# A change to a kernel

A Trainium2 kernel in Tile. Each change is traced through the code before it is run; then its result is given, and at the end why.

## The inputs

From the reference program:

~~~python
D_MODEL = 1024
BATCH = 1
SEQ = 256
DEPTH = 2
N_HEADS_MLA = 8
MLA_QK_NOPE = 64
MLA_QK_ROPE = 32
MLA_V = 64
MLA_Q_RANK = 768
MLA_KV_RANK = 256
MLA_QK = MLA_QK_NOPE + MLA_QK_ROPE
N_HEADS_SB = 8
SB_HEAD = 64
N_HEADS_MOBA = 8
MOBA_HEAD = 64
MOBA_BLOCK = 256
MOBA_TOPK = 3
MOBA_Q_CHUNK = 32
Q_BLOCK = 128
ROPE_THETA = 500000.0
PARTIAL_ROPE_DIM = MOBA_HEAD // 4
D_FF = 4 * D_MODEL
N_BRANCH = 3
EPS = 1e-6
NEG_INF = -1e30
W_MLA = N_HEADS_MLA * MLA_V
W_SB = N_HEADS_SB * SB_HEAD
W_MOBA = N_HEADS_MOBA * MOBA_HEAD
IN_SPLITS = (MLA_Q_RANK, MLA_KV_RANK, MLA_QK_ROPE, 3 * W_SB, 3 * W_MOBA, N_BRANCH * D_MODEL)
D_IN = sum(IN_SPLITS)
SPLIT_POINTS = [int(v) for v in np.cumsum(IN_SPLITS)[:-1]]
HEAD_DIM = 64
FOX_HEADS = 4
NSA_HEADS = 8
NSA_KV_GROUPS = 2
DIL_HEADS = 4
MIX_WIDTH = (FOX_HEADS + NSA_HEADS + DIL_HEADS) * HEAD_DIM
DIL_PATTERNS = ((128, 1), (512, 4), (2048, 16))
ROPE_DIM = HEAD_DIM // 4
CMP_BLOCK = 32
CMP_STRIDE = 16
CMP_HIDDEN = 4 * HEAD_DIM
def setup_inputs(seed=0):
    out = dict(first_inputs(seed))
    for name, value in second_inputs(seed + 1).items():
        if name != "x":
            out[name + "_2"] = value
    return out
def setup_inputs(seed=0):
    import zlib
    import numpy as np
    out = dict(_drawn_inputs(seed))
    spreads = {}
    factors = {'norm1_g': 4.941,
     'norm2_g': 2.817,
     'q_norm_g': 8.0,
     'kv_norm_g': 8.0,
     'b_nsa_gate_2': 22.605,
     'cmp_pos_k_2': 8.0,
     'conv_b_2': 5.143}
    for name, (base, spread) in spreads.items():
        noise = np.random.default_rng([zlib.crc32(name.encode()), seed]).standard_normal(out[name].shape)
        drawn = base * np.exp(spread * noise) if base else spread * noise
        out[name] = __import__('jax').numpy.asarray(drawn.astype(out[name].dtype))
    for name, factor in factors.items():
        out[name] = (out[name] * factor).astype(out[name].dtype)
    return out
~~~

## The kernel

This version passes the check below. Parts that the changes do not touch are left out, as marked.

~~~python
import math
import numpy as np
import concourse.bass as bass
import concourse.tile as tile
from concourse import mybir
F32 = mybir.dt.float32
I32 = mybir.dt.int32
R = mybir.dt.float32r
AF = mybir.ActivationFunctionType
OP = mybir.AluOpType
AX = mybir.AxisListType.X
P = 128
S = 256
D = 1024
# ... lines 15 to 18 left out
def shape_consts():
# ... lines 20 to 46 left out
    first, second = np.concatenate([inv32, inv16] * 2), np.concatenate([inv16] * 2)
# ... lines 48 to 59 left out
class Net:
    def __init__(self, tc, ctx, T, out):
        self.tc, self.nc, self.T, self.out = tc, tc.nc, T, out
        pool = lambda **k: ctx.enter_context(tc.tile_pool(**k))
        self.cp = pool(name="cp", bufs=1)
# ... lines 65 to 83 stand in the diff
        return self.nc.scalar.activation(out, in_, func, **k)
    def tt(self, out, a, b, op):
        return self.nc.vector.tensor_tensor(out, a, b, op=op)
    def ts(self, out, a, s1, op0, s2=None, op1=None):
        if op1 is None:
            return self.nc.vector.tensor_scalar(out, a, s1, None, op0=op0)
        return self.nc.vector.tensor_scalar(out, a, s1, s2, op0=op0, op1=op1)
    def stt(self, out, a, s, b, op0, op1):
        return self.nc.vector.scalar_tensor_tensor(out, a, s, b, op0=op0, op1=op1)
    def mm(self, out, l, r, start, stop):
        self.nc.tensor.matmul(out, l, r, start=start, stop=stop)
    def split(self, H, L, src):
        self.act(H, src)
        self.tt(L, src, H.bitcast(F32), OP.subtract)
    def wload(self, parts, kc, n):
        raw = self.wp.tile([P, kc, n], F32, name=self.nm("wr"), tag="wr", bufs=3)
# ... lines 100 to 129 stand in the diff
        for k0 in range(0, K, step):
            kc = min(step, K - k0)
            w = self.weights(W, k0, kc, c0, n)
            for t in range(2):
                for k in range(kc):
# ... lines 135 to 147 stand in the diff
        cst = cp.tile([P, CONST_W], F32, name="cst", tag="cst")
# ... lines 149 to 151 left out
        self.eps = cp.tile([P, 1], F32, name="eps", tag="eps")
        nc.vector.memset(self.eps, EPS)
        self.one = cp.tile([P, 1], F32, name="one", tag="one")
# ... lines 155 to 160 left out
    def columns(self):
        T, nc = self.T, self.nc
        self.col = {}
        for tag, names in (("col0", ("norm1_g", "norm2_g", "b_ada")),
                           ("col1", ("q_norm_g", "kv_norm_g", "attn_pre_norm_2", "ffn_pre_norm_2"))):
            st = self.g2((P, P))
            at, spans = 0, []
            for n in names:
                m = T[n].shape[0] * T[n].shape[1] // P
# ... lines 170 to 176 stand in the diff
            for n, a, m in spans:
                self.col[n] = [col[:, a + l * m // 2:a + (l + 1) * m // 2] for l in range(2)]
    def rope_tables(self):
        nc, cp = self.nc, self.cp
# ... lines 181 to 183 left out
        for at, n, i0, pos in ((0, 48, 0, "positions"), (96, 16, 48, "positions_2")):
            pi = self.t("posi", [P, 2], I32, 2)
# ... lines 186 to 221 left out
        for name, at, step, s0, c0, half in (("rt0", 0, 48, 0, 24, 16), ("rt1", 0, 48, 16, 40, 8), ("rt2", 96, 16, 0, 8, 8)):
            CS = cp.tile([P, 2, half], F32, name=name + "c", tag=name + "c")
            SN = cp.tile([P, 2, 2, half], F32, name=name + "s", tag=name + "s")
# ... lines 225 to 229 left out
        self.rope_mla, self.rope_mb, self.rope_2 = tabs
    def rope(self, x1, x2, g, tab, t):
        CS, SN, half = tab
        cos = CS[:, t, None, :].to_broadcast([P, g, half])
        nsn = SN[:, t, None, 0, :].to_broadcast([P, g, half])
        sn = SN[:, t, None, 1, :].to_broadcast([P, g, half])
        a = self.t("ropea", [P, g, half], F32, 1)
        b = self.t("ropeb", [P, g, half], F32, 1)
        self.tt(a, x2, nsn, OP.mult)
        self.tt(b, x1, sn, OP.mult)
        self.tt(x1, x1, cos, OP.mult)
        self.tt(x2, x2, cos, OP.mult)
        self.tt(x1, x1, a, OP.add)
        self.tt(x2, x2, b, OP.add)
    def bcast(self, src, n, tag="mod", bufs=2):
        b = (self.b if tag == "bcs" else self.t)(tag, [P, n], F32, bufs)
        self.nc.gpsimd.dma_start(b, src[None, :].to_broadcast([P, n]))
        return b
    def rstd(self, parts, width, junk):
# ... lines 249 to 257 left out
        self.stt(ss[:, 5:6], r, ss[:, 4:5], r, OP.mult, OP.mult)
        self.ts(ss[:, 5:6], ss[:, 5:6], -0.5, OP.mult, 1.5, OP.add)
        self.tt(ss[:, 6:7], ss[:, 5:6], r, OP.mult)
        return ss[:, 6:7]
    def to_hT(self, H, L, src, t, gain, shift=None):
# ... lines 263 to 269 stand in the diff
            for i in range(a, b):
                o, p = h[:, i - a, :], ps[:, (i - a) * P:(i - a + 1) * P]
                g = gain[:, i:i + 1]
                if i % 2:
                    if shift is None:
# ... lines 275 to 281 left out
            sl = (slice(None), slice(a, b), slice(t * P, (t + 1) * P))
            self.split(H[sl], L[sl], h[:, 0:b - a, :])
    def norm_hT(self, gain, shift=None):
        H = self.t("hTh", [P, 8, S], R, 1)
        L = self.t("hTl", [P, 8, S], R, 1)
        for t in range(2):
            xn = self.t("xn", [P, D], F32, 2)
            r = self.rstd([self.x[t]], D, [xn])
            self.ts(xn, self.x[t], r, OP.mult)
# ... lines 291 to 297 stand in the diff
        st = self.t("st", [P, 8], F32, 4)
        sl = (slice(0, P), slice(P, 3 * P))
        for i in range(2):
            self.nc.vector.tensor_tensor_reduce(out=s[:, sl[i]], in0=ps[:, sl[i]], in1=mask[:, sl[i]], scale=1.0,
                                                scalar=3.0e38, op0=OP.add, op1=OP.min, accum_out=st[:, i:i + 1])
        for i in range(2):
            self.act(s[:, sl[i]], s[:, sl[i]], AF.Exp, scale=-1.0, bias=st[:, i:i + 1], accum_out=st[:, 2 + i:3 + i])
        if guard:
            self.ts(st[:, 2:4], st[:, 2:4], 1e-30, OP.max)
        self.nc.vector.reciprocal(st[:, 4:6], st[:, 2:4])
        if rscale is not None:
# ... lines 309 to 315 stand in the diff
        self.act(pT, pt[:, :3 * P])
        return pT
    def av(self, out, v, pT, first, last):
        self.mm(out, v(0), pT[:, 0:S], first, False)
# ... lines 320 to 326 stand in the diff
                pT = self.softmax_heads(qT, kT, mask, rs, guard)
                self.av(o, v, pT, i == 0, i == len(branches) - 1)
        self.split(H[:, chunk, :], L[:, chunk, :], ps[:, 0:S])
    def new_oT(self, n=4):
        return self.b("oTh", [P, n, S], R, 2), self.b("oTl", [P, n, S], R, 2)
    def transpose_rows(self, dst, src, t, scale=None):
# ... lines 333 to 339 stand in the diff
                self.act(dst[i][:, t * P:(t + 1) * P], ps[:, (i - a) * P:(i - a + 1) * P], scale=1.0 if scale is None else scale)
    def c_act(self):
        nc = self.nc
        c8 = self.g2((8, P))
        nc.scalar.dma_start(c8, self.T["c"].rearrange("o (k p) -> (o k) p", p=P))
        e = self.g2((8, P))
        self.act(e, c8, AF.Exp, scale=-1.0)
# ... lines 347 to 386 stand in the diff
            tmp = self.g2()
            self.tt(tmp, acc[h], gate[:, sl], OP.mult)
# ... lines 389 to 395 stand in the diff
        self.tt(zm, ps[:, :3 * P], c["zmask"], OP.add)
        e = self.g2((P, 3 * P))
        self.act(e, zm, AF.Abs)
# ... lines 399 to 405 stand in the diff
        self.tt(zm, zm, rp[:, :3 * P], OP.subtract)
# ... lines 407 to 427 stand in the diff
            else:
                self.tt(e, o, e, OP.mult)
# ... lines 430 to 481 stand in the diff
        for t in range(2):
            xn = self.t("xn", [P, D], F32, 2)
            r = self.rstd([lat[t][:, 0:768]], 768, [xn[:, 0:768]])
            r2 = self.rstd([lat[t][:, 768:1024]], 256, [xn[:, 768:1024]])
            self.ts(xn[:, 0:768], lat[t][:, 0:768], r, OP.mult)
            self.ts(xn[:, 768:1024], lat[t][:, 768:1024], r2, OP.mult)
# ... lines 488 to 495 stand in the diff
                row = self.g2()
# ... lines 497 to 503 stand in the diff
                         pt[0:96, :].rearrange("p (k c) -> p k c", c=P), scale=-1.0 / math.sqrt(96.0))
            self.rows_product(latT, 0, 6, T["w_uq"][l], 384 * part, 384, evac)
        for part in range(2):
            def evac(t, ps, part=part):
                row = self.g2()
                pv = ps.rearrange("p (g d) -> p g d", d=P)
                rv = row[:, 0:384].rearrange("p (g d) -> p g d", d=96)
# ... lines 511 to 562 stand in the diff
            junk = self.t("xn", [P, D], F32, 2)
            r = self.rstd([self.x[t]], D, [junk])
            self.stt(self.x[t], self.x[t], r, g, OP.mult, OP.mult)
    def post_norm(self, acc, g):
        for t in range(2):
            junk = self.t("xn", [P, D], F32, 2)
            r = self.rstd(acc[t], D, [junk[:, 0:512], junk[:, 512:1024]])
            for h in range(2):
                sl = slice(h * 512, (h + 1) * 512)
                tmp = self.g2()
                self.stt(tmp, acc[t][h], r, g[:, sl], OP.mult, OP.mult)
# ... lines 574 to 580 stand in the diff
        k2 = self.b("k2T", [P, 2, S], F32, 1)
        pv = ps.rearrange("p (g c) -> p g c", g=2)
        nc.vector.tensor_copy(k2[0:64], pv[0:64])
        nc.vector.tensor_copy(k2[64:128, :, 0:S - 1], pv[64:128, :, 1:S])
# ... lines 585 to 591 stand in the diff
        win = self.b("win", [P, 16, 32], F32, 1)
        nc.vector.memset(win, 0.0)
        for g in range(2):
            src = k2[:, g, 0:240].rearrange("p (n j) -> p j n", j=16)
            for j0, src in ((0, k2[:, g, 0:240]), (8, k2[:, g, 16:256])):
                sv = src.rearrange("p (n j a) -> p j n a", j=8, a=2)[:, :, :, 0]
                self.tt(win[:, j0:j0 + 8, g * 16:g * 16 + 15], sv,
                        posT[:, j0:j0 + 8, None].to_broadcast([P, 8, 15]), OP.add)
# ... lines 600 to 606 stand in the diff
                j = 8 * u + k
                self.mm(hp[0:32, 0:256], wh[:, j, :], w[k][0], j == 0, False)
                self.mm(hp[0:32, 0:256], wh[:, j, :], w[k][1], False, False)
                self.mm(hp[0:32, 0:256], wl[:, j, :], w[k][0], False, j == 15)
        nc.vector.tensor_copy(win_out, hp[0:32, 0:256])
    def nsa_compressed(self, l, rows_k, rows_v):
        nc, T = self.nc, self.T
# ... lines 614 to 616 left out
        u = self.b("gu", [64, 256], F32, 1)
# ... lines 618 to 629 stand in the diff
        nc.vector.tensor_copy(hT, ps[:, 0:P].rearrange("p (c n) -> p c n", c=2))
        hV = self.b("hidV", [P, 2, P], F32, 1)
        for c in range(2):
            nc.vector.tensor_copy(hV[:, c, :].rearrange("p (i m) -> p i m", i=4),
                                  hT[:, c, None, 32:64].to_broadcast([P, 4, 32]))
        w2 = self.b("w2", [P, 2, 2, 64], F32, 1)
        nc.gpsimd.dma_start(w2[:, 0], T["cmp_w2_k_2"][l].rearrange("(c p) d -> p c d", p=P))
# ... lines 637 to 649 stand in the diff
        self.tt(vb, vp[:, None, 0:64].to_broadcast([P, 8, 64]), self.c["hblk"][:, :, None].to_broadcast([P, 8, 64]), OP.mult)
        return kc, vb
# ... lines 652 to 660 stand in the diff
        gates = self.b("gates", [P, 2, 24], F32, 1)
        kcr, vcr = [None, None], [None, None]
        def evac_q(t, ps):
            row = self.g2()
            self.act(row.rearrange("p (i g d) -> p g i d", i=4, g=2), ps.rearrange("p (g i d) -> p g i d", g=2, i=4))
            rv = row.rearrange("p (g d) -> p g d", d=64)
            self.rope(rv[:, :, 0:8], rv[:, :, 8:16], 8, tab, t)
            self.transpose_rows([nq[:, i, :] for i in range(4)], row, t, -0.125)
        def evac_kv(t, ps):
            kr = self.b("kcr", [P, 2, 2, 64], F32, 2)
            vr = self.b("vcr", [P, 2, 2, 64], F32, 2)
            row = self.g2()
            self.act(row[:, 0:512], ps)
            rv = row.rearrange("p (g d) -> p g d", d=64)
# ... lines 675 to 683 left out
        def evac_w(t, ps):
            row = self.g2()
            self.act(row[:, 0:280], ps)
            rv = row[:, 0:128].rearrange("p (g d) -> p g d", d=64)
# ... lines 688 to 691 left out
            self.tt(gt, row[:, 256:280], bg, OP.add)
            self.act(gt, gt, AF.Exp, scale=-1.0)
            self.ts(gt, gt, 1.0, OP.add)
            nc.vector.reciprocal(gt, gt)
# ... lines 696 to 704 stand in the diff
        sc = self.b("sc", [P, 2, 8, 16], F32, 1)
# ... lines 706 to 716 left out
        self.act(sc, sc, AF.Exp, scale=-1.0)
# ... lines 718 to 723 left out
        for t in range(2):
            self.tt(rd[:, t].rearrange("p (i g) -> p i g", g=2), rd[:, t].rearrange("p (i g) -> p i g", g=2),
# ... lines 726 to 738 stand in the diff
                h = 4 * j + i
                self.mm(o, vb[:, 2 * i + j, :], pcT, True, False)
                for b in range(2):
                    gs = gates.rearrange("p t (h b) -> p t h b", b=3)[:, :, h, 1 + b]
# ... lines 743 to 753 stand in the diff
            self.act(v_n[:, t, 256:512], ps[:, 0:256])
            self.tt(lf[:, t, :], ps[:, 256:260], bf, OP.add)
        self.rows_product(hT, 0, 8, W, 512, 260, evac_f)
# ... lines 757 to 759 left out
        self.act(la, la, AF.Exp, scale=-1.0)
# ... lines 761 to 773 stand in the diff
                h, r = 2 * i + j, slice(64 * j, 64 * j + 64)
# ... lines 775 to 780 stand in the diff
            rv = row.rearrange("p (g d) -> p g d", d=64)
            self.rope(rv[:, :, 0:8], rv[:, :, 8:16], 8, tab, t)
            self.transpose_rows([fqk[:, 4 + i, :] for i in range(2)], row[:, 0:256], t, -0.125)
# ... lines 784 to 794 stand in the diff
            a = order[n]
            if 2 <= a < 6:
                parts = [(slice(64 * j, 64 * j + 64),
                          Wo[256 + 256 * j + 64 * (a - 2):256 + 256 * j + 64 * a, :].rearrange("(k p) c -> p k c", p=64))
                         for j in range(2)]
# ... lines 800 to 810 stand in the diff
            if half == 0:
                nc.gpsimd.dma_start(cr, T["conv_w_2"][l, 0:2].rearrange("j (c p) -> (j c) p", p=P))
# ... lines 813 to 824 stand in the diff
                u = ps[:, m * S:(m + 1) * S]
                ch = chunk + m
                self.act(d, u, AF.Identity, scale=cw[:, 2, ch:ch + 1], bias=cw[:, 3, ch:ch + 1])
                self.stt(d[:, 1:S], u[:, 0:S - 1], cw[:, 1, ch:ch + 1], d[:, 1:S], OP.mult, OP.add)
                self.stt(d[:, 2:S], u[:, 0:S - 2], cw[:, 0, ch:ch + 1], d[:, 2:S], OP.mult, OP.add)
# ... lines 830 to 852 stand in the diff
            self.nc.sync.dma_start(self.out[0, t * P:(t + 1) * P, :], self.x[t])
def network(tc, T, out, layers1=(0, 1), final=True, layers2=(0, 1)):
    from contextlib import ExitStack
    with ExitStack() as ctx:
        n = Net(tc, ctx, T, out)
        n.setup()
        if layers1:
# ... lines 860 to 869 stand in the diff
        with tc.tile_pool(name="b2", bufs=1) as n.bp:
# ... lines 871 to 883 left out
    arrays, T = {}, {}
# ... lines 885 to 887 left out
        T[name] = nc.dram_tensor(f"in_{name}_dram", a.shape, mybir.dt.from_np(a.dtype), kind="ExternalInput").ap()
# ... lines 889 to 896 left out
~~~

## The check

Each version is built for the chip and then run in the instruction-level simulator with its race detector on. The run must end, and the outputs must be finite and agree with the reference within bounds. A version can fail by a data race, a semaphore race, a deadlock, NaN or inf, wrong values, a read of memory that it has not written, or a refusal by the build. The simulator fills memory that was never written with NaN and refuses most reads of bytes that still belong to an earlier tile. Tile gives a tile its slot at its first write; tiles of one tag take their slots in the order in which the code first writes them, while other ready work may be reordered; a deadlock over slots is found when the kernel is built. The race detector takes semaphore waits and drains, with what follows from them, as order. Queue order serves between TensorE's matmuls and transposes, except in the row-tile case below; on another engine it does not order a compute instruction's write after an earlier compute instruction's read, whatever the distance. It also counts as data races, when nothing orders them, two engines on one PSUM bank and 32-partition quadrant, reads included; two matmuls from different row tiles of one tiling mode into one bank and quadrant; and two Pool instructions in which different Q7 cores both read or both write the same 16 partitions, the cores being counted from each operand's start partition. A wait on an engine's compute instruction covers its earlier compute instructions. Most reads of SBUF or PSUM bytes last written under another tensor's name are refused, padding included.

## Change 1, to the kernel above

~~~diff
--- before.py
+++ after.py
@@ -65,19 +65,22 @@
         self.wp = pool(name="wp", bufs=3)
         self.sp = pool(name="sp", bufs=2)
         self.bp = None
+        self.phase = "init"
+        self.nw = 4
+        self.mods, self.todo = {}, []
         self.pp = pool(name="pp", bufs=4, space=bass.MemoryType.PSUM)
         self.n = 0
     def nm(self, s):
         self.n += 1
-        return f"{s}_{self.n}"
+        return f"{s}.{self.phase}_{self.n}"
     def t(self, tag, shape, dt=F32, bufs=2):
         return self.sp.tile(list(shape), dt, name=self.nm(tag), tag=tag, bufs=bufs)
     def b(self, tag, shape, dt=F32, bufs=1):
         return self.bp.tile(list(shape), dt, name=self.nm(tag), tag=tag, bufs=bufs)
     def g2(self, shape=(P, 512), dt=F32):
         return self.sp.tile(list(shape), dt, name=self.nm("g2"), tag="g2", bufs=8)
-    def ps(self):
-        return self.pp.tile([P, 512], F32, name=self.nm("ps"), tag="ps", bufs=4)
+    def at(self):
+        return self.pp.tile([P, 512], F32, name=self.nm("at"), tag="at", bufs=4)
     def acc(self):
         return self.pp.tile([P, 512], F32, name=self.nm("acc"), tag="acc", bufs=4)
     def act(self, out, in_, func=AF.Copy, **k):
@@ -100,30 +103,36 @@
         for sl, ap in parts:
             self.nc.sync.dma_start(raw[sl], ap)
         return raw
+    def granule(self, raw):
+        shape = [P] + list(raw.shape[1:])
+        H = self.wp.tile(shape, R, name=self.nm("wh"), tag="wh", bufs=self.nw)
+        L = self.wp.tile(shape, R, name=self.nm("wl"), tag="wl", bufs=self.nw)
+        self.split(H, L, raw)
+        return H, L
     def wsplit(self, raw, kc, n):
         out = []
         step = max(1, 1024 // n)
         for a in range(0, kc, step):
             m = min(step, kc - a)
-            H = self.wp.tile([P, m, n], R, name=self.nm("wh"), tag="wh", bufs=4)
-            L = self.wp.tile([P, m, n], R, name=self.nm("wl"), tag="wl", bufs=4)
-            self.split(H, L, raw[:, a:a + m, :])
+            H, L = self.granule(raw[:, a:a + m, :])
             out += [(H[:, i, :], L[:, i, :]) for i in range(m)]
         return out
+    def piece(self, W, k0, kc, c0, n):
+        src = W[k0 * P:(k0 + kc) * P, c0:c0 + n].rearrange("(k p) c -> p k c", p=P)
+        return self.wload([(slice(0, P), src)], kc, n)
     def weights(self, W, k0, kc, c0, n):
-        src = W[k0 * P:(k0 + kc) * P, c0:c0 + n].rearrange("(k p) c -> p k c", p=P)
-        return self.wsplit(self.wload([(slice(0, P), src)], kc, n), kc, n)
+        return self.wsplit(self.piece(W, k0, kc, c0, n), kc, n)
     def mm3_rows(self, out, x, xk, w, wk, n, t, first, last, c0=0):
         xs = slice(t * P, (t + 1) * P)
         (xh, xl), (wh, wl) = x, w[wk]
         self.mm(out, xh[:, xk, xs], wh[:, c0:c0 + n], first, False)
         self.mm(out, xh[:, xk, xs], wl[:, c0:c0 + n], False, False)
         self.mm(out, xl[:, xk, xs], wh[:, c0:c0 + n], False, last)
-    def mm3_cols(self, out, x, xk, w, wk, c0, first, last):
-        (xh, xl), (wh, wl) = x, w[wk]
-        self.mm(out, wh[:, c0:c0 + P], xh[:, xk, :], first, False)
-        self.mm(out, wh[:, c0:c0 + P], xl[:, xk, :], False, False)
-        self.mm(out, wl[:, c0:c0 + P], xh[:, xk, :], False, last)
+    def mm3_cols(self, out, x, xk, w, wk, first, last):
+        (xh, xl), (wh, wl) = x, w
+        self.mm(out, wh[:, wk, :], xh[:, xk, :], first, False)
+        self.mm(out, wh[:, wk, :], xl[:, xk, :], False, False)
+        self.mm(out, wl[:, wk, :], xh[:, xk, :], False, last)
     def rows_product(self, x, x0, K, W, c0, n, evac):
         step = 4 if n > 256 else 8
         ps = [self.acc() for _ in range(2)]
@@ -135,13 +144,21 @@
                     self.mm3_rows(ps[t][:, :n], x, x0 + k0 + k, w, k, n, t, k0 + k == 0, k0 + k == K - 1)
         for t in range(2):
             evac(t, ps[t][:, :n])
-    def cols_product(self, x, W, c0, evac, psum=None):
-        w = self.weights(W, 0, 8, c0, 256)
+    def cols_product(self, x, K, W, c0, psum=None):
+        raw = self.piece(W, 0, K, c0, 256)
         ps = (psum or self.acc)()
         for m in range(2):
-            for k in range(8):
-                self.mm3_cols(ps[:, m * S:(m + 1) * S], x, k, w, k, m * P, k == 0, k == 7)
-        evac(ps)
+            w = self.granule(raw[:, :, m * P:(m + 1) * P])
+            for k in range(K):
+                self.mm3_cols(ps[:, m * S:(m + 1) * S], x, k, w, k, k == 0, k == K - 1)
+        return ps
+    def out_product(self, acc, x, xk, w, first, last):
+        for k in range(len(w)):
+            for t in range(2):
+                for h in range(2):
+                    self.mm3_rows(acc[t][h], x, xk + k, w, k, 512, t, first and k == 0, last and k == len(w) - 1, h * 512)
+    def new_acc(self):
+        return [[self.acc() for _ in range(2)] for _ in range(2)]
     def setup(self):
         nc, cp = self.nc, self.cp
         nc.scalar.preload_act_table_set("natural_log_exp_and_others")
@@ -170,7 +187,7 @@
                 nc.gpsimd.dma_start(st[at:at + m, :], T[n].rearrange("l (k p) -> (l k) p", p=P))
                 spans.append((n, at, m))
                 at += m
-            ps = self.ps()
+            ps = self.at()
             nc.tensor.transpose(ps[:, 0:at], st[0:at, :], self.ident[0:at, 0:at])
             col = self.cp.tile([P, at], F32, name=tag, tag=tag)
             nc.vector.tensor_copy(col, ps[:, 0:at])
@@ -263,7 +280,7 @@
         n = src.shape[1] // P
         for a in range(0, n, 4):
             b = min(n, a + 4)
-            ps = self.ps()
+            ps = self.at()
             h = self.g2((P, 4, P))
             for i in range(a, b):
                 self.nc.tensor.transpose(ps[:, (i - a) * P:(i - a + 1) * P], src[:, i * P:(i + 1) * P], self.ident)
@@ -291,7 +308,7 @@
             self.to_hT(H, L, xn, t, gain, shift)
         return H, L
     def softmax_heads(self, qT, kT, mask, rscale=None, guard=False):
-        ps = self.ps()
+        ps = self.at()
         self.mm(ps[:, 0:P], qT[:, 0:P], kT[:, 0:P], True, True)
         self.mm(ps[:, P:3 * P], qT[:, P:S], kT, True, True)
         s = self.t("s", [P, 3 * P], F32, 3)
@@ -309,7 +326,7 @@
             self.tt(st[:, 4:6], st[:, 4:6], rscale, OP.mult)
         for i in range(2):
             self.ts(s[:, sl[i]], s[:, sl[i]], st[:, 4 + i:5 + i], OP.mult)
-        pt = self.ps()
+        pt = self.at()
         for i in range(3):
             self.nc.tensor.transpose(pt[:, i * P:(i + 1) * P], s[:, i * P:(i + 1) * P], self.ident)
         pT = self.t("pT", [P, 3 * P], F32, 2)
@@ -320,7 +337,7 @@
         self.mm(out[:, P:S], v(1), pT[:, S:3 * P], False, last)
     def attend(self, heads, oT, chunk):
         H, L = oT
-        ps = self.ps()
+        ps = self.at()
         for j, branches in enumerate(heads):
             o = ps[64 * j:64 * j + 64, 0:S]
             for i, (qT, kT, mask, v, rs, guard) in enumerate(branches):
@@ -333,7 +350,7 @@
         n = len(dst)
         for a in range(0, n, 4):
             b = min(n, a + 4)
-            ps = self.ps()
+            ps = self.acc()
             for i in range(a, b):
                 self.nc.tensor.transpose(ps[:, (i - a) * P:(i - a + 1) * P], src[:, i * P:(i + 1) * P], self.ident)
             for i in range(a, b):
@@ -347,40 +364,40 @@
         self.ts(e, e, 1.0, OP.add)
         nc.vector.reciprocal(e, e)
         self.tt(c8, c8, e, OP.mult)
-        ps = self.ps()
+        ps = self.at()
         nc.tensor.transpose(ps[:, 0:8], c8, self.ident[0:8, 0:8])
         crep = self.cp.tile([P, 8, 32], F32, name="crep", tag="crep")
         nc.vector.memset(crep, 0.0)
         nc.vector.tensor_copy(crep[:, :, 0], ps[:, 0:8])
         self.crep = crep
-    def ada(self, l, j, rows=False):
-        W = self.T["w_ada"][l]
-        out = self.bcast(self.T["b_ada"][l, j * D:(j + 1) * D], D) if rows else self.t("modc", [P, 8], F32, 8)
-        for h in range(2):
+    def want(self, l, j, rows=False, gain=None):
+        T, cell = self.T, {}
+        def half(h):
+            if not cell:
+                cell["o"] = self.bcast(T["b_ada"][l, j * D:(j + 1) * D], D) if rows else self.t("modc", [P, 8], F32, 8)
+                self.mods[l, j] = cell["o"]
+            out = cell["o"]
             c0 = j * D + h * 512
-            ps = self.ps()
+            ps = self.acc()
             for k0 in (0, 4):
-                src = W[k0 * P:(k0 + 4) * P, c0:c0 + 512].rearrange("(k p) c -> p k c", p=P)
-                raw = self.wload([(slice(0, P), src)], 4, 512)
+                raw = self.piece(T["w_ada"][l], k0, 4, c0, 512)
                 for g in range(4):
                     self.mm(ps[32 * g:32 * g + 32, :], self.crep[:, k0 + g, :], raw[:, g, :], k0 == 0, k0 == 4)
             part = self.g2()
             self.act(part, ps)
-            o = self.ps()
+            o = self.acc()
             if rows:
                 self.mm(o, self.c["quad"], part, True, True)
                 sl = slice(h * 512, (h + 1) * 512)
                 self.tt(out[:, sl], out[:, sl], o, OP.add)
-            else:
-                for i in range(4):
-                    self.mm(o[:, i:i + 1], part[:, i * P:(i + 1) * P], self.c["quad"][:, 0:1], True, True)
-                at = 8 * j + 4 * h
-                self.tt(out[:, 4 * h:4 * h + 4], o[:, 0:4], self.col["b_ada"][l][:, at:at + 4], OP.add)
-        return out
-    def ada_gain(self, l, j, gain):
-        s = self.ada(l, j)
-        self.stt(s, s, 1.0, gain, OP.add, OP.mult)
-        return s
+                return
+            for i in range(4):
+                self.mm(o[:, i:i + 1], part[:, i * P:(i + 1) * P], self.c["quad"][:, 0:1], True, True)
+            at, sl = 8 * j + 4 * h, slice(4 * h, 4 * h + 4)
+            self.tt(out[:, sl], o[:, 0:4], self.col["b_ada"][l][:, at:at + 4], OP.add)
+            if gain is not None:
+                self.stt(out[:, sl], out[:, sl], 1.0, self.col[gain][l][:, sl], OP.add, OP.mult)
+        self.todo += [lambda: half(0), lambda: half(1)]
     def residual_gate(self, t, acc, gate):
         for h in range(2):
             sl = slice(h * 512, (h + 1) * 512)
@@ -389,7 +406,7 @@
             self.tt(self.x[t][:, sl], self.x[t][:, sl], tmp, OP.add)
     def stick_head(self, qT, kT, v, out):
         c = self.c
-        ps = self.ps()
+        ps = self.at()
         self.mm(ps[:, 0:S], kT[:, 0:P], qT, True, True)
         self.mm(ps[:, S:3 * P], kT[:, P:S], qT[:, P:S], True, True)
         zm = self.t("s", [P, 3 * P], F32, 3)
@@ -399,7 +416,7 @@
         self.act(e, e, AF.Exp, scale=-1.0)
         self.act(e, e, AF.Ln, bias=self.one)
         self.stt(e, zm, 0.0, e, OP.max, OP.add)
-        rp = self.ps()
+        rp = self.at()
         self.mm(rp[:, 0:S], c["tri"], e[:, 0:S], True, False)
         self.mm(rp[:, P:S], c["upper"][:, P:S], e[:, S:3 * P], False, True)
         self.mm(rp[:, S:3 * P], c["tri"], e[:, S:3 * P], True, True)
@@ -407,21 +424,12 @@
         aT = self.t("pT", [P, 3 * P], F32, 2)
         self.act(aT, zm, AF.Exp)
         self.av(out, v, aT, True, True)
-    def branch_merge(self, l, hT, gc, oT, W, merged, first, on_pair=None):
+    def branch_merge(self, l, hT, gc, oT, W, merged, first, psum, on_pair=None):
         for i in range(4):
-            z = []
-            self.cols_product(hT, self.T["w_in"][l], gc + i * 256, z.append, self.ps)
-            z = z[0]
+            z = self.cols_product(hT, 8, self.T["w_in"][l], gc + i * 256, psum)
             e = self.g2()
-            self.act(e, z, AF.Exp, scale=-1.0)
-            self.ts(e, e, 1e18, OP.min)
-            self.act(e, e, AF.Ln, bias=self.one)
-            self.act(e, e, AF.Exp, scale=-1.0)
-            w = self.weights(W, 0, 4, i * 256, 256)
-            o = self.ps()
-            for m in range(2):
-                for k in range(4):
-                    self.mm3_cols(o[:, m * S:(m + 1) * S], oT, k, w, k, m * P, k == 0, k == 3)
+            self.sigmoid(e, z)
+            o = self.cols_product(oT, 4, W, i * 256, psum)
             dst = merged[:, 2 * i:2 * i + 2, :].rearrange("p a b -> p (a b)")
             if first:
                 self.tt(dst, o, e, OP.mult)
@@ -430,52 +438,38 @@
                 self.tt(dst, dst, e, OP.add)
             if on_pair is not None:
                 on_pair(i, dst)
-    def block1_layer(self, l):
+    def sigmoid(self, e, z):
+        self.act(e, z, AF.Exp, scale=-1.0)
+        self.ts(e, e, 1e18, OP.min)
+        self.act(e, e, AF.Ln, bias=self.one[0:e.shape[0]])
+        self.act(e, e, AF.Exp, scale=-1.0)
+    def fill(self, n=1):
+        for _ in range(n):
+            if self.todo:
+                ph, self.phase = self.phase, "ada"
+                self.todo.pop(0)()
+                self.phase = ph
+    def block1_layer(self, l, bp):
         nc, T = self.nc, self.T
+        self.bp = bp
         W = T["w_in"][l]
-        B1 = self.ada(l, 0)
-        A1 = self.ada_gain(l, 1, self.col["norm1_g"][l])
+        B1, A1 = self.mods[l, 0], self.mods[l, 1]
+        self.phase = "n1"
         hT = self.norm_hT(A1, B1)
         vt = lambda: self.b("v", [P, 2, 512], F32, 3)
-        qk = self.b("qkT", [P, 8, S], F32, self.nqk)
-        for i in range(4):
-            def evac(ps, i=i):
-                d = qk[:, 2 * i:2 * i + 2, :].rearrange("p a b -> p (a b)")
-                self.act(d, ps, scale=0.125 if i < 2 else 1.0)
-            self.cols_product(hT, W, 1056 + i * 256, evac)
-        v_sb = vt()
-        self.rows_product(hT, 0, 8, W, 2080, 512, lambda t, ps: self.act(v_sb[:, t, :], ps))
-        o_sb = self.new_oT()
-        for i in range(4):
-            ps = self.ps()
-            for j in range(2):
-                h, r = 2 * i + j, slice(64 * j, 64 * j + 64)
-                self.stick_head(qk[r, i, :], qk[r, 4 + i, :], lambda t, h=h: v_sb[:, t, h * 64:h * 64 + 64], ps[r, 0:S])
-            self.split(o_sb[0][:, i, :], o_sb[1][:, i, :], ps[:, 0:S])
-        qkm = self.b("qkT", [P, 8, S], F32, self.nqk)
-        for part in range(2):
-            def evac(t, ps, part=part):
-                row = self.g2()
-                self.act(row, ps)
-                rv = row.rearrange("p (g d) -> p g d", d=64)
-                self.rope(rv[:, :, 0:8], rv[:, :, 8:16], 8, self.rope_mb, t)
-                self.transpose_rows([qkm[:, 4 * part + i, :] for i in range(4)], row, t, -0.125 if part == 0 else None)
-            self.rows_product(hT, 0, 8, W, 2592 + 512 * part, 512, evac)
-        v_mb = vt()
-        self.rows_product(hT, 0, 8, W, 3616, 512, lambda t, ps: self.act(v_mb[:, t, :], ps))
-        o_mb = self.new_oT()
-        cm = self.c["cmask"]
-        for i in range(4):
-            self.attend([[(qkm[64 * j:64 * j + 64, i, :], qkm[64 * j:64 * j + 64, 4 + i, :], cm,
-                           lambda t, h=2 * i + j: v_mb[:, t, h * 64:h * 64 + 64], None, False)] for j in range(2)], o_mb, i)
-        merged = self.b("merged", [P, 8, S], F32, 1)
-        self.branch_merge(l, hT, 5152, o_sb, T["w_o_sb"][l], merged, True)
+        self.want(l, 2, True)
+        self.want(l, 3)
+        self.want(l, 4, gain="norm2_g")
+        if l == 0:
+            self.want(1, 0)
+            self.want(1, 1, gain="norm1_g")
+        self.phase = "lap"
         lat = [self.b("lat", [P, 1056], F32, 2) for _ in range(2)]
         for i in range(3):
             self.rows_product(hT, 0, 8, W, i * 352, 352,
                               lambda t, ps, i=i: self.act(lat[t][:, i * 352:(i + 1) * 352], ps))
-        lh = self.b("qkT", [P, 8, S], R, self.nqk)
-        ll = self.b("qkT", [P, 8, S], R, self.nqk)
+        lh = self.b("qkT", [P, 8, S], R, 4)
+        ll = self.b("qkT", [P, 8, S], R, 4)
         gq = self.b("gq", [P, 8], F32, 2)
         nc.vector.tensor_copy(gq[:, 0:6], self.col["q_norm_g"][l])
         nc.vector.tensor_copy(gq[:, 6:8], self.col["kv_norm_g"][l])
@@ -488,8 +482,18 @@
             self.to_hT(lh, ll, xn, t, gq)
             self.rope(lat[t][:, None, 1024:1040], lat[t][:, None, 1040:1056], 1, self.rope_mla, t)
         latT = (lh, ll)
-        qT = self.b("qkT", [P, 8, S], F32, self.nqk)
-        kT = self.b("qkT", [P, 8, S], F32, self.nqk)
+        self.phase = "sbp"
+        v_sb = vt()
+        self.rows_product(hT, 0, 8, W, 2080, 512, lambda t, ps: self.act(v_sb[:, t, :], ps))
+        self.fill()
+        qk = self.b("qkT", [P, 8, S], F32, 4)
+        for i in range(4):
+            ps = self.cols_product(hT, 8, W, 1056 + i * 256)
+            self.act(qk[:, 2 * i:2 * i + 2, :].rearrange("p a b -> p (a b)"), ps, scale=0.125 if i < 2 else 1.0)
+        self.fill()
+        self.phase = "lap"
+        qT = self.b("qkT", [P, 8, S], F32, 4)
+        kT = self.b("qkT", [P, 8, S], F32, 4)
         v_la = vt()
         for part in range(2):
             def evac(t, ps, part=part):
@@ -497,7 +501,7 @@
                 self.act(row[:, 0:384], ps)
                 rv = row[:, 0:384].rearrange("p (g d) -> p g d", d=96)
                 self.rope(rv[:, :, 64:80], rv[:, :, 80:96], 4, self.rope_mla, t)
-                pt = self.ps()
+                pt = self.acc()
                 for i in range(4):
                     nc.tensor.transpose(pt[0:96, i * P:(i + 1) * P], rv[:, i, :], self.ident)
                 self.act(qT[0:96, 4 * part:4 * part + 4, t * P:(t + 1) * P],
@@ -511,52 +515,83 @@
                 self.act(rv[:, :, 0:64], pv[:, :, 0:64])
                 nc.vector.tensor_copy(rv[:, :, 64:96], lat[t][:, None, 1024:1056].to_broadcast([P, 4, 32]))
                 self.act(v_la[:, t, 256 * part:256 * part + 256].rearrange("p (g d) -> p g d", d=64), pv[:, :, 64:128])
-                pt = self.ps()
+                pt = self.acc()
                 for i in range(4):
                     nc.tensor.transpose(pt[0:96, i * P:(i + 1) * P], rv[:, i, :], self.ident)
                 self.act(kT[0:96, 4 * part:4 * part + 4, t * P:(t + 1) * P],
                          pt[0:96, :].rearrange("p (k c) -> p k c", c=P))
             self.rows_product(latT, 6, 2, T["w_ukv"][l], 512 * part, 512, evac)
+        self.phase = "sba"
+        o_sb = self.new_oT()
+        for i in range(4):
+            ps = self.at()
+            for j in range(2):
+                h, r = 2 * i + j, slice(64 * j, 64 * j + 64)
+                self.stick_head(qk[r, i, :], qk[r, 4 + i, :], lambda t, h=h: v_sb[:, t, h * 64:h * 64 + 64], ps[r, 0:S])
+            self.split(o_sb[0][:, i, :], o_sb[1][:, i, :], ps[:, 0:S])
+        self.phase = "mbp"
+        v_mb = vt()
+        self.rows_product(hT, 0, 8, W, 3616, 512, lambda t, ps: self.act(v_mb[:, t, :], ps))
+        self.fill()
+        qkm = self.b("qkT", [P, 8, S], F32, 4)
+        for part in range(2):
+            def evac(t, ps, part=part):
+                row = self.g2()
+                self.act(row, ps)
+                rv = row.rearrange("p (g d) -> p g d", d=64)
+                self.rope(rv[:, :, 0:8], rv[:, :, 8:16], 8, self.rope_mb, t)
+                self.transpose_rows([qkm[:, 4 * part + i, :] for i in range(4)], row, t, -0.125 if part == 0 else None)
+            self.rows_product(hT, 0, 8, W, 2592 + 512 * part, 512, evac)
+            self.fill()
+        cm = self.c["cmask"]
+        self.phase = "laa"
         o_la = self.new_oT()
         for i in range(4):
             self.attend([[(qT[0:96, 2 * i + j, :], kT[0:96, 2 * i + j, :], cm,
                            lambda t, h=2 * i + j: v_la[:, t, h * 64:h * 64 + 64], None, False)] for j in range(2)], o_la, i)
-        self.branch_merge(l, hT, 6176, o_mb, T["w_o_moba"][l], merged, False)
-        gate1 = self.ada(l, 2, True)
-        B2 = self.ada(l, 3)
-        A2 = self.ada_gain(l, 4, self.col["norm2_g"][l])
-        acc = [[self.acc() for _ in range(2)] for _ in range(2)]
+        self.phase = "mg1"
+        merged = self.b("merged", [P, 8, S], F32, 1)
+        self.branch_merge(l, hT, 5152, o_sb, T["w_o_sb"][l], merged, True, self.acc)
+        self.fill(2)
+        self.phase = "mba"
+        o_mb = self.new_oT()
+        for i in range(4):
+            self.attend([[(qkm[64 * j:64 * j + 64, i, :], qkm[64 * j:64 * j + 64, 4 + i, :], cm,
+                           lambda t, h=2 * i + j: v_mb[:, t, h * 64:h * 64 + 64], None, False)] for j in range(2)], o_mb, i)
+        self.phase = "mg2"
+        self.branch_merge(l, hT, 4128, o_la, T["w_o_mla"][l], merged, False, self.acc)
+        self.fill(20)
+        self.phase = "wout"
+        gate1 = self.mods[l, 2]
+        acc = self.new_acc()
         def out_pair(i, dst):
             mh = self.g2((P, 2, S), R)
             ml = self.g2((P, 2, S), R)
             self.split(mh.rearrange("p a b -> p (a b)"), ml.rearrange("p a b -> p (a b)"), dst)
-            w = self.weights(T["w_out"][l], 2 * i, 2, 0, D)
-            for t in range(2):
-                for k in range(2):
-                    for h in range(2):
-                        self.mm3_rows(acc[t][h], (mh, ml), k, w, k, 512, t, i == 0 and k == 0, i == 3 and k == 1, h * 512)
-        self.branch_merge(l, hT, 4128, o_la, T["w_o_mla"][l], merged, False, out_pair)
+            self.out_product(acc, (mh, ml), 0, self.weights(T["w_out"][l], 2 * i, 2, 0, D), i == 0, i == 3)
+        self.branch_merge(l, hT, 6176, o_mb, T["w_o_moba"][l], merged, False, self.at, out_pair)
         for t in range(2):
             self.residual_gate(t, acc[t], gate1)
-        gate2 = self.ada(l, 5, True)
-        hT = self.norm_hT(A2, B2)
-        acc = [[self.acc() for _ in range(2)] for _ in range(2)]
+    def block1_ffn(self, l):
+        T = self.T
+        self.want(l, 5, True)
+        self.phase = "n2"
+        hT = self.norm_hT(self.mods[l, 4], self.mods[l, 3])
+        self.phase = "ff"
+        acc = self.new_acc()
         for i in range(16):
-            z = []
-            self.cols_product(hT, T["w_ff1"][l], i * 256, z.append, self.ps)
+            z = self.cols_product(hT, 8, T["w_ff1"][l], i * 256, self.at)
             u = self.g2()
-            self.act(u, z[0], AF.Relu)
+            self.act(u, z, AF.Relu)
             self.tt(u, u, u, OP.mult)
             fh = self.g2((P, 2, S), R)
             fl = self.g2((P, 2, S), R)
             self.split(fh.rearrange("p a b -> p (a b)"), fl.rearrange("p a b -> p (a b)"), u)
-            w = self.weights(T["w_ff2"][l], 2 * i, 2, 0, D)
-            for t in range(2):
-                for k in range(2):
-                    for h in range(2):
-                        self.mm3_rows(acc[t][h], (fh, fl), k, w, k, 512, t, i == 0 and k == 0, i == 15 and k == 1, h * 512)
-        for t in range(2):
-            self.residual_gate(t, acc[t], gate2)
+            self.out_product(acc, (fh, fl), 0, self.weights(T["w_ff2"][l], 2 * i, 2, 0, D), i == 0, i == 15)
+            if i in (4, 8):
+                self.fill()
+        for t in range(2):
+            self.residual_gate(t, acc[t], self.mods[l, 5])
     def final_norm(self):
         g = self.bcast(self.T["final_norm_g"], D)
         for t in range(2):
@@ -574,7 +609,7 @@
                 self.tt(self.x[t][:, sl], self.x[t][:, sl], tmp, OP.add)
     def compress(self, l, kv, row, pos, w1, win_out):
         nc = self.nc
-        ps = self.ps()
+        ps = self.at()
         for g in range(2):
             for t in range(2):
                 nc.tensor.transpose(ps[:, g * S + t * P:g * S + (t + 1) * P], row[t][:, g * P:(g + 1) * P], self.ident)
@@ -585,7 +620,7 @@
         nc.vector.memset(k2[64:128, :, S - 1:S], 0.0)
         posr = self.b("posr", [16, P], F32, 1)
         nc.gpsimd.dma_start(posr, pos.rearrange("(j a) d -> j (a d)", a=2))
-        pp = self.ps()
+        pp = self.at()
         nc.tensor.transpose(pp[:, 0:16], posr, self.ident[0:16, 0:16])
         posT = self.b("posT", [P, 16], F32, 1)
         nc.vector.tensor_copy(posT, pp[:, 0:16])
@@ -600,7 +635,7 @@
         wh = self.b("winh", [P, 16, 32], R, 1)
         wl = self.b("winl", [P, 16, 32], R, 1)
         self.split(wh, wl, win)
-        hp = self.ps()
+        hp = self.at()
         for u in range(2):
             w = self.weights(w1, 8 * u, 8, 0, 256)
             for k in range(8):
@@ -618,12 +653,10 @@
         self.tt(u, hid, hid, OP.mult)
         self.ts(u, u, 0.044715, OP.mult, 1.0, OP.add)
         self.tt(u, u, hid, OP.mult)
-        self.act(u, u, AF.Exp, scale=-2.0 * math.sqrt(2.0 / math.pi))
-        self.ts(u, u, 1e18, OP.min)
-        self.act(u, u, AF.Ln, bias=self.one[0:64])
-        self.act(u, u, AF.Exp, scale=-1.0)
+        self.ts(u, u, 2.0 * math.sqrt(2.0 / math.pi), OP.mult)
+        self.sigmoid(u, u)
         self.tt(hid, hid, u, OP.mult)
-        ps = self.ps()
+        ps = self.at()
         for c in range(2):
             nc.tensor.transpose(ps[:, c * 64:c * 64 + 64], hid[:, c * P:(c + 1) * P], self.ident[0:64, 0:64])
         hT = self.b("hidT", [P, 2, 64], F32, 1)
@@ -637,13 +670,13 @@
         nc.gpsimd.dma_start(w2[:, 1], T["cmp_w2_v_2"][l].rearrange("(c p) d -> p c d", p=P))
         kc = self.b("kcb", [P, 32], F32, 1)
         nc.vector.memset(kc, 0.0)
-        kp = self.ps()
+        kp = self.at()
         for g in range(2):
             o = kp[64 * g:64 * g + 64, 0:16]
             for c in range(2):
                 self.mm(o, w2[:, 0, c, :], hT[:, c, 16 * g:16 * g + 16], c == 0, c == 1)
             nc.vector.tensor_copy(kc[64 * g:64 * g + 64, 16 * g:16 * g + 16], o)
-        vp = self.ps()
+        vp = self.at()
         for c in range(2):
             self.mm(vp[:, 0:64], hV[:, c, :], w2[:, 1, c, :], c == 0, c == 1)
         vb = self.b("vcb", [P, 8, 64], F32, 1)
@@ -652,9 +685,11 @@
     def block2_layer(self, l):
         nc, T = self.nc, self.T
         W = T["w_in_2"][l]
+        self.phase = "n3"
         hT = self.norm_hT(self.col["attn_pre_norm_2"][l])
         c = self.c
         tab = self.rope_2
+        self.phase = "nsp"
         nq = self.b("qkT", [P, 8, S], F32, self.nqk)
         v_n = self.b("v", [P, 2, 512], F32, 2)
         v_d = self.b("v", [P, 2, 512], F32, 2)
@@ -696,9 +731,10 @@
         self.rows_product(hT, 0, 8, W, 772, 512, evac_q)
         self.rows_product(hT, 0, 8, W, 1284, 512, evac_kv)
         self.rows_product(hT, 0, 8, W, 1796, 280, evac_w)
+        self.phase = "nsc"
         mix = self.b("mixh", [P, 8, S], R, 1), self.b("mixl", [P, 8, S], R, 1)
         kc, vb = self.nsa_compressed(l, kcr, vcr)
-        sp = self.ps()
+        sp = self.at()
         for t in range(2):
             for i in range(4):
                 self.mm(sp[:, t * P + i * 32:t * P + i * 32 + 32], nq[:, i, t * P:(t + 1) * P], kc, True, True)
@@ -726,13 +762,14 @@
                     gv[:, t, :, :, 0], OP.mult)
         self.tt(sc.rearrange("p t h n -> p (t h) n"), sc.rearrange("p t h n -> p (t h) n"),
                 rd.rearrange("p t h -> p (t h)")[:, :, None].to_broadcast([P, 16, 16]), OP.mult)
-        pp = self.ps()
+        pp = self.at()
         for t in range(2):
             nc.tensor.transpose(pp[:, t * P:(t + 1) * P], sc[:, t].rearrange("p h n -> p (h n)"), self.ident)
         pcT = self.b("pcT", [P, S], F32, 1)
         self.act(pcT, pp[:, 0:S])
+        self.phase = "nsa"
         for i in range(4):
-            ps = self.ps()
+            ps = self.at()
             for j in range(2):
                 o = ps[64 * j:64 * j + 64, 0:S]
                 r = slice(64 * j, 64 * j + 64)
@@ -743,11 +780,11 @@
                     pT = self.softmax_heads(nq[r, i, :], nq[r, 4 + b, :], c["cmask"], gs, True)
                     self.av(o, lambda t: v_n[:, t, 128 * b + 64 * j:128 * b + 64 * j + 64], pT, False, b == 1)
             self.split(mix[0][:, 2 + i, :], mix[1][:, 2 + i, :], ps[:, 0:S])
+        self.phase = "fxp"
         fqk = self.b("qkT", [P, 8, S], F32, self.nqk)
         for i in range(2):
-            def evac(ps, i=i):
-                self.act(fqk[:, 2 * i:2 * i + 2, :].rearrange("p a b -> p (a b)"), ps, scale=-0.125 if i == 0 else 1.0)
-            self.cols_product(hT, W, i * 256, evac)
+            ps = self.cols_product(hT, 8, W, i * 256)
+            self.act(fqk[:, 2 * i:2 * i + 2, :].rearrange("p a b -> p (a b)"), ps, scale=-0.125 if i == 0 else 1.0)
         bf = self.bcast(T["b_forget_2"][l], 4, "bcs", 2)
         lf = self.b("lf", [P, 2, 4], F32, 1)
         def evac_f(t, ps):
@@ -761,13 +798,14 @@
         self.act(la, la, AF.Ln, bias=self.one)
         self.stt(lf2, lf2, 0.0, la, OP.min, OP.subtract)
         def fox_mask(h):
-            cp = self.ps()
+            cp = self.at()
             self.mm(cp[:, 0:S], lf[:, 0, h:h + 1].to_broadcast([P, P]), c["upper"], True, False)
             self.mm(cp[:, P:S], lf[:, 1, h:h + 1].to_broadcast([P, P]), c["upper"][:, 0:P], False, True)
             m = self.g2((P, 3 * P))
             self.tt(m[:, 0:P], cp[:, 0:P], c["cmask"][:, 0:P], OP.add)
             self.tt(m[:, P:3 * P], cp[:, 0:S], c["cmask"][:, P:3 * P], OP.add)
             return m
+        self.phase = "fxa"
         for i in range(2):
             heads = []
             for j in range(2):
@@ -775,6 +813,7 @@
                 heads.append([(fqk[r, i, :], fqk[r, 2 + i, :], fox_mask(h),
                                lambda t, h=h: v_n[:, t, 256 + h * 64:320 + h * 64], None, True)])
             self.attend(heads, mix, i)
+        self.phase = "dip"
         def evac_d(t, ps):
             row = self.g2()
             self.act(row, ps)
@@ -784,11 +823,13 @@
             self.transpose_rows([fqk[:, 6 + i, :] for i in range(2)], row[:, 256:512], t)
         self.rows_product(hT, 0, 8, W, 2076, 512, evac_d)
         self.rows_product(hT, 0, 8, W, 2588, 256, lambda t, ps: self.act(v_d[:, t, 0:256], ps))
+        self.phase = "dia"
         for i in range(2):
             self.attend([[(fqk[64 * j:64 * j + 64, 4 + i, :], fqk[64 * j:64 * j + 64, 6 + i, :], c["dmask"],
                            lambda t, h=2 * i + j: v_d[:, t, h * 64:h * 64 + 64], None, True)] for j in range(2)], mix, 6 + i)
+        self.phase = "wo2"
         pg = self.bcast(T["attn_post_norm_2"][l], D)
-        acc = [[self.acc() for _ in range(2)] for _ in range(2)]
+        acc = self.new_acc()
         Wo = T["w_out_2"][l]
         order = [2, 3, 4, 5, 0, 1, 6, 7]
         for n in range(0, 8, 2):
@@ -800,11 +841,9 @@
                 w = self.wsplit(self.wload(parts, 2, D), 2, D)
             else:
                 w = self.weights(Wo, a, 2, 0, D)
-            for t in range(2):
-                for k in range(2):
-                    for h in range(2):
-                        self.mm3_rows(acc[t][h], mix, a + k, w, k, 512, t, n == 0 and k == 0, n == 6 and k == 1, h * 512)
+            self.out_product(acc, mix, a, w, n == 0, n == 6)
         self.post_norm(acc, pg)
+        self.phase = "cw"
         cw = self.b("cw", [P, 4, 44], F32, 1)
         for half in range(2):
             cr = self.b("cr", [88, P], F32, 1)
@@ -813,12 +852,14 @@
             else:
                 nc.gpsimd.dma_start(cr[0:44], T["conv_w_2"][l, 2].rearrange("(c p) -> c p", p=P))
                 nc.gpsimd.dma_start(cr[44:88], T["conv_b_2"][l].rearrange("(c p) -> c p", p=P))
-            ps = self.ps()
+            ps = self.at()
             nc.tensor.transpose(ps[:, 0:88], cr, self.ident[0:88, 0:88])
             nc.vector.tensor_copy(cw[:, 2 * half:2 * half + 2, :].rearrange("p a b -> p (a b)"), ps[:, 0:88])
+        self.phase = "n4"
         hT = self.norm_hT(self.col["ffn_pre_norm_2"][l])
         pg = self.bcast(T["ffn_post_norm_2"][l], D)
-        acc = [[self.acc() for _ in range(2)] for _ in range(2)]
+        acc = self.new_acc()
+        self.phase = "ff2"
         def conv(dst, ps, chunk):
             for m in range(2):
                 d = dst[:, m * S:(m + 1) * S]
@@ -830,23 +871,16 @@
         for i in range(11):
             ca = self.g2()
             cb = self.g2()
-            self.cols_product(hT, T["w_up_2"][l], i * 256, lambda ps: conv(ca, ps, 2 * i), self.ps)
-            self.cols_product(hT, T["w_up_2"][l], 2816 + i * 256, lambda ps: conv(cb, ps, 22 + 2 * i), self.ps)
+            conv(ca, self.cols_product(hT, 8, T["w_up_2"][l], i * 256, self.at), 2 * i)
+            conv(cb, self.cols_product(hT, 8, T["w_up_2"][l], 2816 + i * 256, self.at), 22 + 2 * i)
             e = self.g2()
-            self.act(e, ca, AF.Exp, scale=-1.0)
-            self.ts(e, e, 1e18, OP.min)
-            self.act(e, e, AF.Ln, bias=self.one)
-            self.act(e, e, AF.Exp, scale=-1.0)
+            self.sigmoid(e, ca)
             self.tt(ca, ca, cb, OP.mult)
             self.tt(ca, ca, e, OP.mult)
             fh = self.g2((P, 2, S), R)
             fl = self.g2((P, 2, S), R)
             self.split(fh.rearrange("p a b -> p (a b)"), fl.rearrange("p a b -> p (a b)"), ca)
-            w = self.weights(T["w_down_2"][l], 2 * i, 2, 0, D)
-            for t in range(2):
-                for k in range(2):
-                    for h in range(2):
-                        self.mm3_rows(acc[t][h], (fh, fl), k, w, k, 512, t, i == 0 and k == 0, i == 10 and k == 1, h * 512)
+            self.out_product(acc, (fh, fl), 0, self.weights(T["w_down_2"][l], 2 * i, 2, 0, D), i == 0, i == 10)
         self.post_norm(acc, pg)
     def store(self):
         for t in range(2):
@@ -860,10 +894,14 @@
             n.c_act()
         n.rope_tables()
         n.columns()
-        n.nqk = 4
-        with tc.tile_pool(name="b1", bufs=1) as n.bp:
-            for l in layers1:
-                n.block1_layer(l)
+        for l in layers1:
+            if (l, 0) not in n.mods:
+                n.want(l, 0)
+                n.want(l, 1, gain="norm1_g")
+                n.fill(4)
+            with tc.tile_pool(name="b1", bufs=1) as bp:
+                n.block1_layer(l, bp)
+            n.block1_ffn(l)
         if final:
             n.final_norm()
         n.nqk = 2
~~~

### Trace

1. The diff, hunk by hunk.
 - `__init__`: adds `phase`, `nw = 4`, `mods`, `todo`. `ps()` becomes `at()`, tag "at", 4 slots. `acc()` keeps tag "acc", 4 slots. Names carry the phase.
 - `granule`, `wsplit`, `piece`, `weights`: the same wr/wh/wl tags, refactored. `mm3_cols` takes one (H, L) pair and `wh[:, wk, :]`.
 - `cols_product(x, K, W, c0, psum)`: one granule per 128 columns, returns its PSUM tile. `out_product` and `new_acc` are new.
 - `columns`, `to_hT`, `softmax_heads`, `attend`, `stick_head`: `ps` to `at`. `transpose_rows` now takes `acc`.
 - `ada`/`ada_gain` become `want`, which queues two closures; each takes two `acc()` tiles. `fill` runs them.
 - `branch_merge`: takes `psum`, uses `sigmoid`.
 - `block1_layer`: reordered, fills inserted; `pt` is now `acc`. `block1_ffn` is new, with fills at i = 4 and 8.
 - Block 2: `ps` to `at`, phases, `out_product`, `sigmoid`.
 - `network`: one pool "b1" per layer, the ffn outside it.

2. PSUM total. One `[P, 512]` F32 tile is 2048 bytes, one bank. "at" 4 plus "acc" 4 gives 8 banks, the whole of PSUM as the Trainium skill's PSUM page gives it. The build has room.

3. Granules. With K = 8, `raw[:, :, m * P:(m + 1) * P]` is [128, 8, 128], 1024 elements, 4096 bytes. The old `wsplit` at n = 256 used step 4, [128, 4, 256], also 4096 bytes. With K = 4 it is 512 elements, smaller than the slot. `wh[:, wk, :]` is [128, 128] for k = 0..7, in range. Columns m = 0 and m = 1 give the same products as before, with start at k == 0 and stop at k == K-1. The m = 1 start clears has_written bits and no data, and m = 0 has finished accumulating by then. Closed.

4. `out_product`. `self.weights(..., 2 * i, 2, 0, D)` has n = 1024, so step = 1, giving two tiles and len(w) = 2. First trip: `first and k == 0` holds for each of the four accumulators, once each. Last trip: i == 3 (or 15, 10) and k == 1. Each accumulator owns its bank, so changing the nesting to k, t, h leaves each sum intact. Closed.

5. Are the `mods` keys present when read? For l = 0, `network` queues (0,0), (0,1), four closures, and `fill(4)` runs them. In `block1_layer` five wants queue ten closures. Fills: 1 after v_sb, 1 after qk, 1 after v_mb, 2 within the two parts, 2 after mg1, then `fill(20)` empties the list. `self.mods[l, 2]` is read after that. For l = 1, (1,0) and (1,1) already exist. `modc` tiles: (0,0), (0,1), (0,3), (0,4), (1,0), (1,1), (1,3), (1,4), exactly 8 for 8 slots. No KeyError.

6. Gain. Half h computes `out[:, sl]` as o plus b_ada, then (out + 1) * gain[:, sl] over the same 4 columns. The old version did it over 8 columns. `want(l, 3)` has no gain, and `mods[l, 4], mods[l, 3]` go to `norm_hT(gain, shift)`, as A2, B2 did. Values agree.

7. Slots of "qkT" (4) in block 1: lh, ll, qk, qT, then kT fifth. Does kT wait on itself? kT is first written in the evac of part 0 of the w_ukv loop, while part 1's `rows_product(latT, 6, 2, ...)` still reads lh. Part 1's matmuls do not read kT. Their acc tiles follow ps0, ps1, pt(t0), pt(t1). The part 0 ps tiles are freed by their ACT reads into row and v_la, so ps0' and ps1' can take those two slots while both pt tiles wait for kT. Part 1's work can go ahead, being ready work that may be reordered. Then lh is freed. No forced cycle is shown here. qkm comes sixth and takes ll's or another freed slot.

8. "v" has 3 tiles (v_sb, v_la, v_mb) in 3 slots. oTh/oTl have 2: o_sb, o_la, then o_mb waits for o_sb, whose last readers are in mg1, coded before mba and independent of o_mb. Closed.

9. "acc" within `block1_layer`. Fills stand between products. mg1 and mg2 take z and o from `acc`, one at a time. Before wout, `fill(20)` has drained the list; then `acc = self.new_acc()` takes four, and the last `branch_merge` uses `self.at`. `out_pair` takes no PSUM tile. `gate1` is `mods[l, 2]`, whose closures' acc tiles are first written before those four. `residual_gate` then reads the four and frees them. No cycle.

10. "acc" within `block1_ffn`. `self.want(l, 5, True)` queues two closures and runs neither. `acc = self.new_acc()` makes four tiles. At i = 0, `out_product` first writes acc[0][0], acc[0][1], acc[1][0], acc[1][1]: slots 4 of 4 taken. At i = 4, `self.fill()` runs half(0): `ps = self.acc()`, a fifth tile of tag "acc", then `o = self.acc()`, a sixth. Could the fifth get a slot? One of the four has to be released, after its last access. That access is in `residual_gate(t, acc[t], self.mods[l, 5])`, at the end, which executes `self.tt(tmp, acc[h], gate[:, sl], OP.mult)`.

11. What does that read need? For h = 0, `gate[:, 0:512]` is written by half(0)'s `self.tt(out[:, sl], out[:, sl], o, OP.add)`. That needs o, from `self.mm(o, self.c["quad"], part, True, True)`, and part is copied from ps. ps is the tile that waits. For h = 1, `gate[:, 512:1024]` is written by half(1), run at i = 8, whose ps is the seventh tile, first written after the fifth. So each of the four slots is held by a read that depends on the fifth tile's first write.

12. Can reordering break it? Running i = 5..15 ahead finishes the sums but frees nothing, since the gate read is still an accessor. Writing the fifth tile before the first four is excluded, because tiles of one tag are first written in code order. Is the list possibly empty? `fill(20)` had emptied it, so the two closures of (l, 5) are exactly what i = 4 and i = 8 pop. The removed code ran `gate2 = self.ada(l, 5, True)` before the accumulators and from the other tag, "ps". The cycle is closed on every schedule, already at l = 0.

13. Remaining places. `sigmoid(u, u)` in block 2: u is pre-multiplied by 2·sqrt(2/π), then Exp with scale -1, the same exponent; bias `self.one[0:64]` matches 64 partitions. `conv` gets its PSUM tile directly from `self.at`. Block 2's `rows_product` and `transpose_rows` use at most two plus four acc tiles a product, those of the transposes freed by their copies, and no fill runs there. The ffn runs after b1 closes and uses no `self.b`. Nothing else breaks.

14. Weighing. No legality or space fault was found, and values agree by the hunks traced. The one fault is the ring in steps 10 to 12: the fifth "acc" tile waits for an FFN accumulator, whose release waits for the gate computed through that tile. It is certain, and slots are assigned at build. The forecast is that the build reports a deadlock over the "acc" slots.

Verdict before the run: it deadlocks (chance of passing: 3 in 100).

### Result

The version deadlocked.

~~~text
DeadlockException: Deadlock detected!
Tile mod.ada_1577_9185 (needed by I-9186, InstDMACopy from kernel.py::263) is waiting for a slot of tag 'mod' of pool 'sp' (bufs=2); all of that tag's slots are held by mod.ada_734_4186, mod.ada_989_5807.
Tile acc.ada_735_4188 (needed by I-4191, InstMatmult from kernel.py::97) is waiting for a slot of tag 'acc' of pool 'pp' (bufs=4); all of that tag's slots are held by acc.ff_660_3682, acc.ff_661_3683, acc.ff_662_3684, acc.ff_663_3685.
Tile wr.ff_777_4472 (needed by I-4473, InstDMACopy from kernel.py::104) is waiting for a slot of tag 'wr' of pool 'wp' (bufs=3); all of that tag's slots are held by wr.ada_736_4189, wr.ada_737_4195, wr.ff_768_4406.
Tile wh.ff_770_4409 (needed by I-4411, InstActivation from kernel.py::87) is waiting for a slot of tag 'wh' of pool 'wp' (bufs=4); all of that tag's slots are held by wh.ff_750_4274, wh.ff_752_4278, wh.ff_764_4374, wh.ff_766_4378.
If the tiles on a line above must be live at the same time, raise bufs= for their tag or give some of them another tag.
  line 931, in kernel: with tile.TileContext(nc) as tc:
~~~

## Trying a fix

Steps 10 to 12 found this: `acc.ada_735` is the fifth tile, `acc.ff_660` to `acc.ff_663` the held accumulators. The `wr`, `wh` and `mod` lines follow from it. The gate halves need the other tag, `at`, whose FFN tiles are short-lived; the interleaved fills can then stay.

~~~diff
--- before.py
+++ after.py
@@ -379,5 +379,5 @@
             out = cell["o"]
             c0 = j * D + h * 512
-            ps = self.acc()
+            ps = self.at()
             for k0 in (0, 4):
                 raw = self.piece(T["w_ada"][l], k0, 4, c0, 512)
@@ -386,5 +386,5 @@
             part = self.g2()
             self.act(part, ps)
-            o = self.acc()
+            o = self.at()
             if rows:
                 self.mm(o, self.c["quad"], part, True, True)
~~~

Every `fill` stands where no `at` tile is live in code order, and a half keeps at most two of the four, so the ring opens and PSUM stays at 8 banks. The remaining risk is `kT`, the fifth `qkT` tile, which still relies on part 1's matmuls running ahead; the message lists no `qkT` wait, and those products keep their `acc` order. Values are untouched. Chance of passing: 86 in 100.

The patched version passed the check.

The run confirms that the build finds an order and the check passes; the patched version was not run on a chip. The patch cures the fault: no half draws on the tag that the FFN accumulators hold. It gives up more than the fault required, since the halves filled in `block1_layer` and before it leave "acc" too. "need the other tag" is too strong: running the halves before `self.new_acc()` would also open the ring.

## Why change 1 failed

The stated check gives the rule: a tile takes its slot at its first write, and a tag's tiles are first written in code order. So a tile whose result is needed to release the slots ahead of it can never start when those fill its tag. Before the change, `gate2 = self.ada(l, 5, True)` stood ahead of the accumulators and drew on tag "ps", so the gate did not wait for an accumulator's slot and there was no ring.

On a chip. The build stops while the instructions are being ordered, so no program exists and nothing reaches a chip.

The trace in hindsight. The forecast of a deadlock was right, by the right cause; steps 10 and 11 decided it.

Step 12 is false in "Running i = 5..15 ahead finishes the sums". `part = self.g2()` of `half(0)` waits for its PSUM tile, and i = 5's `u = self.g2()` has the same tag and comes later in code order. So i = 5 cannot reach its `out_product`. The message agrees: counting names, `wh.ff_750_4274` and `wh.ff_752_4278` are i = 5's output weights, still held. The step's conclusion stands.

The pass of the patched version settles the open doubt of step 7: the build finds a slot for `kT` in "qkT".

To carry over. When deferred work is slipped into a stretch of code in which every slot of a tag is held, check whether releasing those slots depends on that work's result, and if so whether the work draws from the same tag.
